# A change to a kernel

A Trainium2 kernel in Tile for eight cores. Each change is traced through the code before it is run; then its result is given, and at the end why.

## The inputs

From the reference program:

~~~python
D_MODEL = 2048
BATCH = 1
SEQ = 256
DEPTH = 1
N_META = 16
Q_BLOCK = 128
HEAD_DIM = 128
FOX_HEADS = 6
FOX_W = FOX_HEADS * HEAD_DIM
DIFF_HEADS = 4
DIFF_QK = 64
DIFF_V = 128
DIFF_W = DIFF_HEADS * DIFF_V
CONV_CH = 768
CONV_WIDTH = 31
MIX_W = FOX_W + DIFF_W + CONV_CH
D_FF = 5632
FFN_CONV = 3
EPS = 1e-6
SUBLN_EPS = 1e-5
FOX_SCALE = HEAD_DIM ** -0.5
DIFF_SCALE = DIFF_QK ** -0.5
O_FQ = 0
O_FK = O_FQ + FOX_W
O_FV = O_FK + FOX_W
O_FF = O_FV + FOX_W
O_DQ = O_FF + FOX_HEADS
O_DK = O_DQ + DIFF_HEADS * 2 * DIFF_QK
O_DV = O_DK + DIFF_HEADS * 2 * DIFF_QK
O_CG = O_DV + DIFF_W
N_IN = O_CG + 2 * CONV_CH
kernel_name = "hymba_fox_conformer_diffattn_block"
_drawn_inputs = setup_float32
def setup_float32(seed: int = 0) -> dict:
    key = jax.random.key(0)
    ks = jax.random.split(key, 24)
    f32 = jnp.float32
    def nrm(k, shape, scale):
        return jax.random.normal(k, shape, f32) * scale
    def gain(k, shape):
        return 1.0 + 0.05 * jax.random.normal(k, shape, f32)
    return {
        "x": nrm(ks[0], (BATCH, SEQ, D_MODEL), 1.0),
        "meta_tokens": nrm(ks[1], (N_META, D_MODEL), 1.0),
        "w_in": nrm(ks[2], (DEPTH, D_MODEL, N_IN), D_MODEL ** -0.5),
        "b_f": nrm(ks[3], (DEPTH, FOX_HEADS), 0.1),
        "lam_q1": nrm(ks[4], (DEPTH, DIFF_QK), 0.1),
        "lam_k1": nrm(ks[5], (DEPTH, DIFF_QK), 0.1),
        "lam_q2": nrm(ks[6], (DEPTH, DIFF_QK), 0.1),
        "lam_k2": nrm(ks[7], (DEPTH, DIFF_QK), 0.1),
        "g_sub": gain(ks[8], (DEPTH, DIFF_V)),
        "w_dw": nrm(ks[9], (DEPTH, CONV_WIDTH, CONV_CH), CONV_WIDTH ** -0.5),
        "b_dw": nrm(ks[10], (DEPTH, CONV_CH), 0.02),
        "ln_g": gain(ks[11], (DEPTH, CONV_CH)),
        "ln_b": nrm(ks[12], (DEPTH, CONV_CH), 0.02),
        "w_out": nrm(ks[13], (DEPTH, MIX_W, D_MODEL), MIX_W ** -0.5),
        "w_gate": nrm(ks[14], (DEPTH, D_MODEL, D_FF), D_MODEL ** -0.5),
        "w_up": nrm(ks[15], (DEPTH, D_MODEL, D_FF), D_MODEL ** -0.5),
        "w_ffn_conv": nrm(ks[16], (DEPTH, FFN_CONV, D_FF), FFN_CONV ** -0.5),
        "w_down": nrm(ks[17], (DEPTH, D_FF, D_MODEL), D_FF ** -0.5),
        "g_pre_mix": gain(ks[18], (DEPTH, D_MODEL)),
        "g_post_mix": gain(ks[19], (DEPTH, D_MODEL)),
        "g_pre_ffn": gain(ks[20], (DEPTH, D_MODEL)),
        "g_post_ffn": gain(ks[21], (DEPTH, D_MODEL)),
    }
def setup_float32(seed=0):
    import zlib
    import numpy as np
    out = dict(_drawn_inputs(seed))
    spreads = {}
    factors = {'lam_k1': 3.619, 'lam_q2': 3.831, 'b_dw': 3.338, 'ln_b': 6.34}
    for name, (base, spread) in spreads.items():
        noise = np.random.default_rng([zlib.crc32(name.encode()), seed]).standard_normal(out[name].shape)
        drawn = base * np.exp(spread * noise) if base else spread * noise
        out[name] = __import__('jax').numpy.asarray(drawn.astype(out[name].dtype))
    for name, factor in factors.items():
        out[name] = (out[name] * factor).astype(out[name].dtype)
    return out
def setup_inputs():
    return {k: jnp.asarray(v).astype(jnp.bfloat16) for k, v in setup_float32(0).items()}
~~~

## The kernel

This version passes the check below. Parts that the changes do not touch are left out, as marked.

~~~python
from contextlib import ExitStack
import concourse.bass as bass
import concourse.tile as tile
from concourse import mybir
AX = ("core_a", "core_b", "hbm")
BF = mybir.dt.bfloat16
F32 = mybir.dt.float32
A = mybir.AluOpType
AF = mybir.ActivationFunctionType
XAX = mybir.AxisListType.X
ET = mybir.EngineType
FOX_SCALE = 128.0 ** -0.5
DIFF_SCALE = 0.125
NEG = -1.0e30
LAM_INIT = 0.2
GROUP = [list(range(8))]
def input_shard_spec():
    return {
        "w_out": (None, AX, None),
        "w_gate": (None, None, AX),
        "w_up": (None, None, AX),
        "w_ffn_conv": (None, None, AX),
        "w_down": (None, AX, None),
    }
class InOrder:
    def __init__(self, tc, engine):
        self.tc, self.engine, self.last = tc, engine, None
        self.info = mybir.DependencyInfo(mybir.DependencyClass.NoSync, mybir.DependencyReason.DATA)
    def __getattr__(self, name):
        call = getattr(self.engine, name)
        def issue(*args, **kwargs):
            made = call(*args, **kwargs)
            if self.last is not None:
                self.tc.add_manual_dep(made.ins, self.last.ins.name, self.info, reason="order")
            self.last = made
            return made
        return issue
def kernel(tc, ins, outs):
    nc = tc.nc
    gp = InOrder(tc, nc.gpsimd)
    dv = InOrder(tc, nc.vector)
# ... lines 42 to 49 left out
    dep_order = mybir.DependencyInfo(mybir.DependencyClass.NoSync, mybir.DependencyReason.DATA)
    def after(a, b, info=dep_sync):
        tc.add_manual_dep(a.ins, b.ins.name, info, reason="order")
        return a
    def preload(name, prev):
        p = nc.scalar.preload_act_table_set(name)
        return after(p, prev, dep_order)
    def warm(dst, lhsT, rhs, n, prev):
        for _ in range(n):
            prev = after(nc.tensor.matmul(dst, lhsT=lhsT, rhs=rhs, start=True, stop=True), prev, dep_order)
        return prev
# ... lines 61 to 63 left out
    with tc.sbuf_pool(name="big", bufs=1) as big:
        T = lambda shape, dt, name: big.tile(shape, dt, name=name)
# ... lines 66 to 68 left out
        wo = T([128, 2, 2048], BF, "wo")
        wg = T([128, 16, 704], BF, "wg")
        wu = T([128, 16, 704], BF, "wu")
        wd = T([128, 6, 2048], BF, "wd")
        vt = T([128, 128], BF, "vt")
        vdw = T([62, 128], BF, "vdw")
# ... lines 75 to 80 left out
        gpost = T([128, 256], BF, "gpost")
        ident = T([128, 128], BF, "ident")
        ones = T([128, 128], BF, "ones")
        eps = T([128, 2], F32, "eps")
        onesf = T([128, 128], F32, "onesf")
        Q4 = T([128, 128], F32, "Q4")
        J = T([128, 8, 16], BF, "J")
# ... lines 88 to 90 left out
        xnT = T([128, 16, 272], BF, "xnT")
        vT = T([128, 128], F32, "vT")
        hT = T([128, 16, 33], F32, "hT")
        yT = T([128, 2, 8, 33], BF, "yT")
        comb = T([128, 16, 128], BF, "comb")
        stat = T([1, 2, 258], F32, "stat")
        rstat = T([8, 2, 258], F32, "rstat")
        recv = T([128, 2, 8, 8, 33], BF, "recv")
        send = T([128, 2, 8, 8, 33], BF, "send")
        agS = T([128, 2, 8, 33], BF, "agS")
        every = T([128, 2, 8, 8, 33], BF, "every")
        rsS = T([128, 33], F32, "rsS")
        rsR = T([128, 8, 33], F32, "rsR")
        drecv = T([128, 2, 2048], BF, "drecv")
        fin = T([128, 2, 256], BF, "fin")
        finall = T([128, 2, 8, 256], BF, "finall")
        sm = T([128, 64], F32, "sm")
        prv = T([128, 32], F32, "prv")
        sdum = T([1, 16], F32, "sdum")
        rdum = T([8, 16], F32, "rdum")
        h2r = T([128, 2, 256], F32, "h2r")
        h2p = T([128, 2, 2, 128], BF, "h2p")
        hot = T([128, 512], BF, "hot")[:]
        xa, xb, xm, xo = wd[:, 0, :], wd[:, 1, :], wd[0:16, 2, :], wd[0:33, 3, :]
        if True:
            dma = nc.sync.dma_start
            nc.vector.memset(hot, 0.0)
            with tc.psum_pool(name="hot", bufs=1) as hp:
                hps = hp.tile([128, 512], F32, name="hps")
                for _ in range(8):
# ... lines 121 to 139 left out
            dma(out=w3[:, :, 256:258], in_=wv[:, :, bass.ds(pf, 2)])
            dma(out=bfb[:], in_=ins["b_f"][:, bass.ds(rot * 2, 2)].to_broadcast([128, 2]))
            for i, n in enumerate(("lam_q1", "lam_k1", "lam_q2", "lam_k2")):
                dma(out=vt[55 + i:56 + i, 0:64], in_=ins[n][0:1, :])
            d_w1 = [dma(out=w1[:, 8 * i:8 * i + 8], in_=wv[:, 8 * i:8 * i + 8, bass.ds(p1, 256)]) for i in range(2)]
# ... lines 145 to 153 left out
            def big_dma(**kw):
                d = dma(**kw)
                after(d, chain[-3 if len(chain) > 2 else -2])
                chain.append(d)
            big_dma(out=wo[:, 0], in_=wov[:, 0])
            dma(out=vt[16:32, :], in_=ins["g_post_mix"][0].rearrange("(c p) -> c p", p=128))
            dma(out=vt[32:48, :], in_=ins["g_pre_ffn"][0].rearrange("(c p) -> c p", p=128))
            big_dma(out=wo[:, 1], in_=wov[:, 1])
            for j in range(3):
                dma(out=vt[64 + 5 * j:69 + 5 * j, :], in_=fc[j, 0:640].rearrange("(b p) -> b p", p=128))
            dma(out=vt[79:82, 0:64], in_=fc[:, 640:704])
            big_dma(out=wg[:, 0:2], in_=wgv[:, 0:2])
            dma(out=xo[0:16, :], in_=x[bass.ds(pid * 16, 16), :])
            dma(out=xo[16:32, :], in_=x[bass.ds(pid * 16 + 128, 16), :])
            dma(out=xo[32:33, :], in_=meta[bass.ds(ge1 + 14, 1), :])
            big_dma(out=wg[:, 2:4], in_=wgv[:, 2:4])
            for i in range(2, 6):
                big_dma(out=wg[:, 2 * i:2 * i + 2], in_=wgv[:, 2 * i:2 * i + 2])
            gp.memset(ident[:], 0.0)
            gp.affine_select(out=ident[:], in_=ident[:], pattern=[[-1, 128]], compare_op=A.not_equal, fill=1.0, base=0, channel_multiplier=1)
            gp.memset(ones[:], 1.0)
            gp.memset(onesf[:], 1.0)
            gp.memset(eps[:, 0:1], 1e-6)
# ... lines 177 to 179 left out
            gp.memset(sdum[:], 0.0)
            gp.memset(J[:], 0.0)
            gp.tensor_copy(out=J[0:16], in_=ident[0:16, 0:16].unsqueeze(1).to_broadcast([16, 8, 16]))
            gp.memset(J2[:], 0.0)
            gp.tensor_copy(out=J2[0:16], in_=ident[0:16, 0:16].unsqueeze(2).to_broadcast([16, 16, 8]))
            gp.memset(yT[:, :, 2:8, 32:33], 0.0)
        with tc.collective(replica_groups=GROUP, shared_outs=[rdum[:], rstat[:], recv[:], every[:], rsR[:], drecv[:], finall[:]], sems=13) as cc:
            s_st, s_a0, s_a1, s_ag0, s_ag1, s_rs, s_d0, s_d1, s_d2, s_f0, s_f1, s_x, s_f2 = cc.sems
            typ = ge3 + ge5
            def prep(arm, pps, tags, dg=None, wT=None, hb=None):
                turn = [0]
                def xtile(shape, dt, name):
                    t = tags[turn[0] % len(tags)]
                    turn[0] += 1
                    return pps.tile(shape, dt, name=name, tag=t, bufs=1 if t in ("pt", "x") else 2)
                if True:
                    junk, junk2 = (send[:, i].rearrange("p s c t -> p (s c t)")[:, 0:2048] for i in range(2))
                    vgT, Qm = prv[:, 0:16], prv[:, 16:32]
                    gp.memset(Qm, 1.0)
                    gp.affine_select(out=Qm, in_=Qm, pattern=[[-8, 16]], compare_op=A.is_ge, fill=0.0, base=0, channel_multiplier=1)
                    gp.affine_select(out=Qm, in_=Qm, pattern=[[8, 16]], compare_op=A.is_ge, fill=0.0, base=7, channel_multiplier=-1)
                    pvb = xtile([128, 16], BF, "pvb")
                    pe.transpose(pvb[:], vg[:], ident[:16, :16])
                    dv.tensor_copy(vgT, pvb[:])
                    tiles = ((xa, 128, 16), (xb, 128, 144), (xm, 16, 0))
                    def xtr(i, q, per, eng):
                        xt, n, off = tiles[i]
                        ps = xtile([128, per, n], BF, "xps")
                        for k in range(per):
                            c = q * per + k
                            pe.transpose(ps[:, k, :], xt[:n, 128 * c:128 * c + 128], ident[:n, :n])
                        if eng == "dv":
                            dv.tensor_tensor(out=xnT[:, q * per:(q + 1) * per, off:off + n], in0=ps[:], in1=vgT[:, q * per:(q + 1) * per].unsqueeze(2).to_broadcast([128, per, n]), op=A.mult)
                        else:
                            for k in range(per):
                                c = q * per + k
                                ac.activation(out=xnT[:, c, off:off + n], in_=ps[:, k, :], func=AF.Identity, scale=vgT[:, c:c + 1])
# ... lines 217 to 222 left out
                    def hot(n):
                        for _ in range(n):
                            pe.matmul(hb[:], lhsT=ident[:], rhs=xa[:, 0:512], start=True, stop=True)
# ... lines 226 to 238 left out
                    hot(2)
                    ac.activation(out=junk[:, 0:256], in_=xm2[:], func=AF.Square, accum_out=sm[:, 3:4])
                    ac.activation(out=junk, in_=xa, func=AF.Square, accum_out=sm[:, 0:1])
                    dv.tensor_tensor_reduce(out=junk2, in0=xb, in1=xb, scale=1.0, scalar=0.0, op0=A.mult, op1=A.add, accum_out=sm[:, 1:2])
                    def finish_norm():
                        pv, p16, pq = hb[:, 0:16], hb[:, 16:32], hb[:, 128:256]
                        pe.matmul(pv[0:16, 0:1], lhsT=Qm, rhs=sm[:, 3:4], start=True, stop=True)
                        Jf = J2[:].rearrange("p a b -> p (a b)")
                        pe.matmul(pq, lhsT=Jf, rhs=Jf, start=True, stop=True)
                        pe.matmul(p16, lhsT=J[:].rearrange("p a b -> p (a b)"), rhs=ident[:, 0:16], start=True, stop=True)
                        ac.copy(out=sm[:16, 2:3], in_=pv[0:16, 0:1])
                        ac.activation(out=sm[:, 4:7], in_=sm[:, 0:3], func=AF.Ln, scale=1.0 / 2048, bias=eps[:, 0:1])
                        ac.activation(out=rcol[:], in_=sm[:, 4:7], func=AF.Exp, scale=-0.5)
                        if arm == 2:
                            ac.preload_act_table_set("silu_and_others")
                        dv.tensor_copy(Q4[:], pq)
                        dv.tensor_copy(P16[:], p16)
                        for i, (xt, n, off) in enumerate(tiles):
                            dv.tensor_scalar(out=dgf[:n, i, :n], in0=ident[:n, :n], scalar1=rcol[:n, i:i + 1], scalar2=None, op0=A.mult)
                return finish_norm
            def w_out_stage(arm):
                consts()
                with tc.psum_pool(name="wps", bufs=4) as pp:
                    for c in range(16):
                        ps = pp.tile([128, 8, 33], F32, name="wo", tag="wo")
                        for k in range(2):
                            nc.tensor.matmul(ps[:], lhsT=wo[:, k, 128 * c:128 * c + 128], rhs=yT[:, k, :, :], start=(k == 0), stop=(k == 1))
                        if c % 2:
                            nc.vector.tensor_copy(send[:, c // 8, :, c % 8, :], ps[:])
                        else:
                            tl = nc.scalar.copy(out=send[:, c // 8, :, c % 8, :], in_=ps[:])
                        if c == 7:
                            cc.remote_dma_broadcast_einops(recv[:, 0], send[:, 0], remote_sem=s_a0, rearrange="R p S c t -> S p R c t")
                        if c == 15:
                            cc.remote_dma_broadcast_einops(recv[:, 1], send[:, 1], remote_sem=s_a1, rearrange="R p S c t -> S p R c t")
                    if arm == 2:
                        preload("natural_log_exp_and_others", tl)
            def mid(arm):
                with tc.sbuf_pool(name="md", bufs=1) as sb, tc.psum_pool(name="mps", bufs=4) as pp:
                    L = lambda shape, dt, name: sb.tile(shape, dt, name=name)
                    px = pp.tile([128, 16, 34], BF, name="px", tag="px", bufs=1)
                    for c in range(16):
                        tm = nc.tensor.transpose(px[:, c, 0:33], xo[:, 128 * c:128 * c + 128], ident[:33, :33])
                    nc.vector.tensor_copy(hT[:], px[:, :, 0:33])
                    dm = pp.tile([128, 512], F32, name="dm", tag="dm", bufs=1)
                    def wm(n, prev):
                        return warm(dm[:], ident[:], wo[:, 0, 0:512], n, prev)
                    tm = wm((8, 3, 0)[arm], tm)
                    mg = L([128, 16, 33], F32, "mg")
                    mgg = L([128, 16, 33], F32, "mgg")
                    hgT = L([128, 16, 33], F32, "hgT")
                    sq = L([128, 16, 33], BF, "sq")
                    sq2 = L([128, 16, 33], BF, "sq2")
                    rs = L([128, 33], F32, "rs")
                    h2 = L([128, 16, 33], F32, "h2")
                    gg = L([128, 16], F32, "gg")
                    nc.vector.tensor_tensor(out=gg[:], in0=vT[:, 16:32], in1=vT[:, 32:48], op=A.mult)
                    gp.tensor_tensor(out=hgT[:], in0=hT[:], in1=vT[:, 32:48].unsqueeze(2).to_broadcast([128, 16, 33]), op=A.mult)
                    pss = pp.tile([128, 512], F32, name="pss", tag="pss", bufs=1)[:, 0:33]
                    rds = []
                    bc8 = lambda v: v.unsqueeze(2).to_broadcast([128, 8, 33])
                    rsb = rs[:].unsqueeze(1).to_broadcast([128, 8, 33])
                    halves = (slice(0, 8), slice(8, 16))
                    for hf in range(2):
                        cs = halves[hf]
                        cc.wait_inc((s_a0, s_a1)[hf], 16, acquire=[recv[:, hf]])
                        ps = pp.tile([128, 8, 33], F32, name="rd", tag="wo")
                        rds.append(ps)
                        for s in range(8):
                            mm = nc.tensor.matmul(ps[:], lhsT=ident[:], rhs=recv[:, hf, s], start=(s == 0), stop=(s == 7))
                            if s == 0:
                                after(mm, tm, dep_order)
                        nc.scalar.activation(out=sq[:, cs, :], in_=ps[:], func=AF.Square)
                        dv.tensor_tensor(out=mgg[:, cs, :], in0=ps[:], in1=bc8(gg[:, cs]), op=A.mult)
                        dv.tensor_tensor(out=mg[:, cs, :], in0=ps[:], in1=bc8(vT[:, 16 + 8 * hf:24 + 8 * hf]), op=A.mult)
                        for c in range(8):
                            tm = after(nc.tensor.matmul(pss, lhsT=ones[:], rhs=sq[:, 8 * hf + c, :], start=(hf == 0 and c == 0), stop=(hf == 1 and c == 7)), mm, dep_order)
                        if hf == 0:
                            tm = wm((4, 4, 1)[arm], tm)
                    tm = wm(11, tm)
                    nc.scalar.activation(out=rs[:], in_=pss, func=AF.Ln, scale=1.0 / 2048, bias=eps[:, 0:1])
                    nc.scalar.activation(out=rs[:], in_=rs[:], func=AF.Exp, scale=-0.5)
                    for hf in range(2):
                        cs = halves[hf]
                        dv.tensor_tensor(out=mgg[:, cs], in0=mgg[:, cs], in1=rsb, op=A.mult)
                        dv.tensor_tensor(out=agS[:, hf], in0=mgg[:, cs], in1=hgT[:, cs], op=A.add)
                        cc.remote_dma_broadcast_einops(every[:, hf], agS[:, hf], remote_sem=(s_ag0, s_ag1)[hf], repeat="R p c t -> S p R c t")
                    for hf, eng in ((0, gp), (1, dv)):
                        cs = halves[hf]
                        eng.tensor_tensor(out=mg[:, cs], in0=mg[:, cs], in1=rsb, op=A.mult)
                        eng.tensor_tensor(out=h2[:, cs], in0=mg[:, cs], in1=hT[:, cs], op=A.add)
                        nc.scalar.activation(out=sq2[:, cs], in_=h2[:, cs], func=AF.Square)
                    pss2 = pp.tile([128, 512], F32, name="pss2", tag="pss", bufs=1)[:, 0:33]
                    for c in range(16):
                        mm = nc.tensor.matmul(pss2, lhsT=ones[:], rhs=sq2[:, c, :], start=(c == 0), stop=(c == 15))
                        if c == 0:
                            after(mm, tm, dep_order)
                    tm = wm(3, mm)
                    nc.scalar.activation(out=rsS[:], in_=pss2, func=AF.Ln, scale=1.0 / 2048, bias=eps[:, 0:1])
                    tl = nc.scalar.activation(out=rsS[:], in_=rsS[:], func=AF.Exp, scale=-0.5)
                    cc.remote_dma_broadcast_einops(rsR[:], rsS[:], remote_sem=s_rs, repeat="R p t -> S p R t")
                    preload("silu_and_others", tl)
                    for t in range(2):
                        for b in range(2):
                            dv.tensor_copy(h2p[:, t, b].rearrange("p (i j) -> p j i", j=8), h2[:, b::2, 16 * t:16 * t + 16])
                    ph = pp.tile([128, 2, 256], F32, name="ph", tag="wo")
                    for t in range(2):
                        for b in range(2):
                            tm = after(nc.tensor.matmul(ph[:, t, 128 * b:128 * b + 128], lhsT=h2p[:, t, b], rhs=ident[:], start=True, stop=True), tm, dep_order)
                    dv.tensor_copy(h2r[:], ph[:])
                    return tm
            def conv_send():
                return cc.remote_dma_broadcast_einops(rstat[:], stat[:], remote_sem=s_st, rearrange=None, repeat="R p a f -> S (R p) a f")
            def proj_ws(pool, w, h, tag):
                ps = pool.tile([128, 272], F32, name="pj", tag=tag)
                for c in range(16):
                    pe.matmul(ps[:], lhsT=w[:, c, 128 * h:128 * h + 128], rhs=xnT[:, c, :], start=(c == 0), stop=(c == 15))
                return ps
            def make_R(pool, tag):
                rp = pool.tile([128, 272], F32, name="rp", tag=tag, bufs=1 if tag == "pt" else 2)
                for i, (n, off) in enumerate(((128, 16), (128, 144), (16, 0))):
                    pe.matmul(rp[:, off:off + n], lhsT=onesf[:n, :], rhs=dgf[:n, i, :n], start=True, stop=True)
                nc.scalar.copy(out=Rb[:], in_=rp[:])
            def vec_T(pool, tag):
                pv = pool.tile([128, 128], BF, name="pv2", tag=tag, bufs=1 if tag == "pt" else 2)
                pe.transpose(pv[:], vt[:], ident[:])
                dv.tensor_copy(vT[:], pv[:])
            def wg_rest(prev):
                for i in range(6, 8):
                    after(dma(out=wg[:, 2 * i:2 * i + 2], in_=wgv[:, 2 * i:2 * i + 2]), prev)
            def attention(fox):
                conv_send()
                with tc.sbuf_pool(name="at", bufs=1) as sb, tc.psum_pool(name="aps", bufs=2) as pp:
                    L = lambda shape, dt, name: sb.tile(shape, dt, name=name)
                    hb = pp.tile([128, 512], F32, name="hb", tag="hb", bufs=1)
                    finish_norm = prep(0 if fox else 1, pp, ("pt", "sA", "sB", "sA", "sB"), hb=hb)
                    nm = 1 if fox else 2
                    nmap = 2 * nm
                    PM = 128
# ... lines 378 to 381 left out
                    E = L([128, 4], BF, "E")
# ... lines 383 to 390 left out
                    if fox:
                        U = L([128, 3, 272], BF, "U")
# ... lines 393 to 427 left out
                    if fox:
                        for i, (n, off) in enumerate(toks):
                            ps = pp.tile([128, 258], F32, name="pv", tag="sB")
# ... lines 431 to 439 left out
                    def v_tile(i):
                        n, off = toks[i]
                        ps = pp.tile([128, 256], BF, name="vtr", tag="sB")
                        for h in range(2):
                            pe.transpose(ps[:n, 128 * h:128 * h + 128], vTs[:, h, off:off + n], ident[:])
                        nc.scalar.mul(out=vs[:n, i, :], in_=ps[:n, :], mul=rcol[:n, i:i + 1])
# ... lines 446 to 461 left out
                    def lambdas():
                        pl = pp.tile([128, 2], F32, name="pl", tag="sB")
                        nc.vector.tensor_tensor(out=lam[0:64, 0:2], in0=vT[0:64, 55:59:2], in1=vT[0:64, 56:60:2], op=A.mult)
                        pe.matmul(pl[:], lhsT=onesf[0:64, :], rhs=lam[0:64, 0:2], start=True, stop=True)
                        nc.scalar.activation(out=lam[:, 2:4], in_=pl[:], func=AF.Exp)
                        nc.vector.tensor_tensor(out=nlam[:], in0=lam[:, 3:4], in1=lam[:, 2:3], op=A.subtract)
                        nc.vector.tensor_scalar(out=nlam[:], in0=nlam[:], scalar1=-LAM_INIT, scalar2=None, op0=A.add)
                        for i in (1, 3):
                            nc.vector.tensor_copy(coefM[32 * i:32 * i + 32, :], nlam[32 * i:32 * i + 32, :])
                        nc.vector.tensor_scalar(out=gs8[:], in0=vT[:, 54:55], scalar1=1.0 - LAM_INIT, scalar2=None, op0=A.mult)
                    for h in range(2):
                        ps = proj_ws(pp, w1, h, "sA")
                        if h == 0:
                            wg_rest(pe.last)
                            vec_T(pp, "pt")
                            if not fox:
                                v_tile(0)
                                v_tile(1)
                        elif not fox:
                            v_tile(2)
                        if fox:
                            nc.vector.scalar_tensor_tensor(out=qT[:, h, 0, :], in0=ps[:], scalar=FOX_SCALE, in1=Rb[:], op0=A.mult, op1=A.mult)
                            gp.tensor_copy(out=qM[:, h, 32 * h:32 * h + 2], in_=qT[:, h, 0, 14:16])
                        else:
                            for m in range(2):
                                P = slice(64 * m, 64 * m + 64)
                                i = 2 * h + m
                                nc.vector.scalar_tensor_tensor(out=qT[P, h, m, :], in0=ps[P, :], scalar=DIFF_SCALE, in1=Rb[P, :], op0=A.mult, op1=A.mult)
                                gp.tensor_copy(out=qM[P, i, 32 * i:32 * i + 2], in_=qT[P, h, m, 14:16])
                    if fox:
                        pc = pp.tile([128, 272], F32, name="pc", tag="pt", bufs=1)
                        ui = (1, 2, 0)
                        for n in range(6):
                            i, w = n // 2, n % 2
                            pe.matmul(pc[:], lhsT=lfx[:, i, w, :], rhs=U[:, ui[i], :], start=(n == 0), stop=(n == 5))
                        nc.scalar.copy(out=Crow[0:2, :], in_=pc[0:2, :])
                        nc.vector.tensor_tensor(out=Crow[32:34, :], in0=pc[0:2, :], in1=Crow[0:2, :], op=A.subtract)
                    ptM = L([128, 2, 258], BF, "ptM")
# ... lines 500 to 504 left out
                    def scores(g):
# ... lines 506 to 508 left out
                        ps = pp.tile([128, 2, 512 if blk == 0 else 256], F32, name="S", tag=tag)
# ... lines 510 to 517 left out
                    def smax(g, ps):
                        blk, hs = groups[g]
                        nk = 272 if blk == 0 else 144
                        u = sb.tile([128, 3, 2], F32, name="u", bufs=4)
                        e = sb.tile([128, 2, 272], BF, name="e", bufs=4)
                        nc.vector.reduce_max(out=u[:, 0, :], in_=ps[:, :, :nk], axis=XAX, negate=True)
                        for i in range(2):
                            nc.scalar.activation(out=e[:, i, :nk], in_=ps[:, i, :nk], func=AF.Exp, bias=u[:, 0, i:i + 1], accum_out=u[:, 1, i:i + 1])
                        return u, e
                    def norm(u):
                        dg = sb.tile([128, 2, 128], BF, name="dg", bufs=4)
                        nc.vector.reciprocal(u[:, 2, :], u[:, 1, :])
                        for i in range(2):
                            (gp if i else nc.vector).tensor_scalar(out=dg[:, i, :], in0=ident[:], scalar1=u[:, 2, i:i + 1], scalar2=c2[:, i:i + 1], op0=A.mult, op1=A.mult)
                        return dg
                    def heat(n):
                        for _ in range(n):
                            pe.matmul(hb[:, 0:256], lhsT=ident[:], rhs=wo[:, 0, 0:256], start=True, stop=True)
# ... lines 536 to 542 left out
                    psm = pp.tile([128, 512], F32, name="psm", tag="pt", bufs=1)
# ... lines 544 to 561 left out
                    pm = pp.tile([128, 4], F32, name="pm", tag="pt", bufs=1)
# ... lines 563 to 565 left out
                    def pv(h, parts):
                        pM = pp.tile([128, 512], F32, name="pM", tag="sB")
                        pAB = pp.tile([128, 384], F32, name="pAB", tag="sA")
# ... lines 569 to 580 left out
                    def pvo(h):
                        o = pp.tile([128, 512], F32, name="o", tag="sA")
                        hs = slice(128 * h, 128 * h + 128)
                        pe.matmul(o[:, 0:258], lhsT=vs[:, 2, hs], rhs=ptM[:, h, :], start=True, stop=False)
                        pe.matmul(o[:, 2:258], lhsT=vs[:, 0, hs], rhs=ptA[:, h, :], start=False, stop=False)
                        pe.matmul(o[:, 130:258], lhsT=vs[:, 1, hs], rhs=ptB[:, h, :], start=False, stop=True)
                        return o
                    def fin_head(h, o):
# ... lines 589 to 594 left out
                        else:
                            sq = sb.tile([128, 258], BF, name="sq", bufs=2)
                            rs = sb.tile([128, 258], F32, name="rs", bufs=2)
                            nc.scalar.activation(out=sq[:], in_=o[:, 0:258], func=AF.Square)
                            pn = pp.tile([128, 258], F32, name="pn", tag="sB")
# ... lines 600 to 621 left out
                    heat(6 if fox else 14)
                cc.wait_inc(s_st, 16, acquire=[rstat[:]])
            def conv():
                with ExitStack() as ctx:
                    sb = ctx.enter_context(tc.sbuf_pool(name="cv", bufs=1))
                    dg = sb.tile([128, 62, 128], BF, name="dg")
                    wT = sb.tile([128, 62], BF, name="wT")
                    with tc.psum_pool(name="cps", bufs=2) as pp:
                        hb = pp.tile([128, 512], F32, name="hb", tag="hb", bufs=1)
                        finish_norm = prep(2, pp, ("x", "a", "g", "a", "g"), dg, wT, hb)
                        L = lambda shape, dt, name: sb.tile(shape, dt, name=name)
# ... lines 633 to 636 left out
                        ND = 6
# ... lines 638 to 656 left out
                        st = pp.tile([128, 2, 512], F32, name="st", tag="st", bufs=1)
                        def conv_mm(h, part):
                            if part == 0:
                                pcs.append(pp.tile([128, 258], F32, name="pc", tag="g"))
                            for j in (range(ND, 18), range(18, 31))[part]:
                                pe.matmul(pcs[h][:], lhsT=dg[:, 31 * h + j, :], rhs=up[:, h, 14 + j:14 + j + 258], start=(j == ND), stop=(j == 30))
                        def conv_dve():
                            for j in range(ND):
                                for h in range(2):
                                    src, w = up[:, h, 14 + j:14 + j + 258], wTf[:, 31 * h + j:31 * h + j + 1]
                                    if j == 0:
                                        dv.tensor_scalar(out=acc[:, h, :], in0=src, scalar1=w, scalar2=None, op0=A.mult)
                                    else:
                                        dv.scalar_tensor_tensor(out=acc[:, h, :], in0=src, scalar=w, in1=acc[:, h, :], op0=A.mult, op1=A.add)
                        def conv_bias(h):
                            dv.tensor_scalar(out=acc[:, h, :], in0=acc[:, h, :], scalar1=vT[:, 48 + h:49 + h], scalar2=None, op0=A.add)
                        def conv_post(h, pc):
                            dv.scalar_tensor_tensor(out=u2[:, h, :], in0=pc[:], scalar=0.5, in1=acc[:, h, :], op0=A.mult, op1=A.add)
                            dv.tensor_tensor(out=sq[:, h, :], in0=u2[:, h, :], in1=u2[:, h, :], op=A.mult)
                        def conv_stat(h):
                            pe.matmul(st[:, 0, 0:258], lhsT=ones[:], rhs=u2[:, h, :], start=(h == 0), stop=(h == 1))
                            return pe.matmul(st[:, 1, 0:258], lhsT=ones[:], rhs=sq[:, h, :], start=(h == 0), stop=(h == 1))
                        pcs = []
                        conv_dve()
                        conv_mm(0, 0)
                        vec_T(pp, "a")
                        conv_bias(0)
                        conv_bias(1)
                        conv_mm(0, 1)
                        conv_post(0, pcs[0])
                        conv_mm(1, 0)
                        conv_mm(1, 1)
                        conv_stat(0)
                        conv_post(1, pcs[1])
                        cm = conv_stat(1)
                        nc.vector.tensor_copy(stat[:, 0], st[0:1, 0, 0:258])
                        nc.scalar.copy(out=stat[:, 1], in_=st[0:1, 1, 0:258])
                        wms = warm(hb[:], ident[:], wo[:, 0, 0:512], 4, cm)
                        conv_send()
                        cc.wait_inc(s_st, 16, acquire=[rstat[:]])
                        pmn = pp.tile([128, 258], F32, name="pmn", tag="a")
                        pe2 = pp.tile([128, 258], F32, name="pe2", tag="a")
                        m1 = nc.tensor.matmul(pmn[:], lhsT=M8[:], rhs=rstat[:, 0, :], start=True, stop=True)
                        m2 = after(nc.tensor.matmul(pe2[:], lhsT=M8[:], rhs=rstat[:, 1, :], start=True, stop=True), m1, dep_order)
                        after(m1, wms, dep_order)
                        wms = warm(hb[:], ident[:], wo[:, 0, 0:512], 12, m2)
                        wg_rest(m2)
                        va = L([128, 258], F32, "va")
                        d = L([128, 2, 258], F32, "d")
                        nc.scalar.activation(out=va[:], in_=pmn[:], func=AF.Square)
                        dv.tensor_tensor(out=va[:], in0=pe2[:], in1=va[:], op=A.subtract)
                        dv.tensor_scalar(out=va[:], in0=va[:], scalar1=0.0, scalar2=None, op0=A.max)
                        nc.scalar.activation(out=va[:], in_=va[:], func=AF.Ln, bias=eps[:, 0:1])
                        tl = nc.scalar.activation(out=va[:], in_=va[:], func=AF.Exp, scale=-0.5)
                        preload("silu_and_others", tl)
                        dy = L([128, 2, 8, 33], F32, "dy")
                        gp.memset(dy[:, :, 2:8, 32:33], 0.0)
                        for h in range(2):
                            dv.tensor_tensor(out=d[:, h, :], in0=u2[:, h, :], in1=pmn[:], op=A.subtract)
                        for h in range(2):
                            dv.tensor_tensor(out=dy[:, h, 0:2, 32], in0=d[:, h, 0:2], in1=va[:, 0:2], op=A.mult)
                            dv.tensor_tensor(out=dy[:, h, :, 0:32].rearrange("p r (t i) -> p t r i", t=2), in0=d[:, h, 2:258].rearrange("p (t r i) -> p t r i", t=2, r=8), in1=va[:, 2:258].rearrange("p (t r i) -> p t r i", t=2, r=8), op=A.mult)
                            tl = nc.scalar.activation(out=yT[:, h], in_=dy[:, h], func=AF.Silu, scale=vT[:, 50 + h:51 + h], bias=vT[:, 52 + h:53 + h])
            def consts():
                gp.memset(Sm[:], 0.0)
                for j in range(8):
                    gp.tensor_copy(out=Sm[:, j, :, j], in_=P16[:])
                gp.tensor_copy(out=comb[:, :, 0:64], in_=wg[:, :, 640:704])
            def tail(tm):
                nat = lambda v: v.rearrange("p (t r i) -> p t r i", t=2, r=8)
                sl33 = lambda v: v[:, :, 0:32].rearrange("p r (t i) -> p t r i", t=2)
                cc.wait_inc(s_x, 16, acquire=[rdum[:]])
                for hf in range(2):
                    cc.wait_inc((s_ag0, s_ag1)[hf], 16, acquire=[every[:, hf]])
                cc.wait_inc(s_rs, 16, acquire=[rsR[:]])
                with tc.sbuf_pool(name="ff", bufs=2) as sb, tc.psum_pool(name="fps", bufs=2) as pp:
                    act = sb.tile([128, 6, 256], BF, name="act", bufs=1)
                    dsend = sb.tile([128, 2, 2048], BF, name="dsend", bufs=1)
                    slb = sb.tile([128, 6, 256], F32, name="slb", bufs=1)
                    gp.memset(act[64:128, 5, :], 0.0)
                    def gate_post(b, pg):
                        P = 64 if b == 5 else 128
                        gs = sb.tile([128, 258], F32, name="gs")
# ... lines 740 to 742 left out
                        cv = sb.tile([128, 256], F32, name="cv")
# ... lines 744 to 749 left out
                    def up_post(b, pu):
                        P = 64 if b == 5 else 128
                        nc.vector.tensor_tensor(out=nat(act[:P, b, :]), in0=pu, in1=nat(slb[:P, b]), op=A.mult)
                    def block(w, b, tag, n=33):
                        ps = pp.tile([128, 8, 33], F32, name="fb", tag=tag)
                        for c in range(16):
                            lw = comb[:, c, :] if b == 5 else w[:, c, 128 * b:128 * b + 128]
                            mm = nc.tensor.matmul(ps[:, :, 0:n], lhsT=lw, rhs=every[:, c // 8, :, c % 8, 0:n], start=(c == 0), stop=(c == 15))
                            if first:
                                after(mm, first.pop(), dep_order)
                        return ps, mm
# ... lines 761 to 777 left out
                    us = sb.tile([64, 256], F32, name="us")
# ... lines 779 to 785 left out
                    def down(t, q):
                        pieces = ((512 * q, 512),) if (t, q) != (1, 3) else ((1536, 256), (1792, 256))
                        for i, (lo, w) in enumerate(pieces):
                            ps = pp.tile([128, 512], F32, name="dn", tag="dn")[:, 0:w]
                            for n, k in enumerate((0, 1, 2, 5, 3, 4)):
                                pe.matmul(ps, lhsT=act[:, k, 128 * t:128 * t + 128], rhs=wd[:, k, lo:lo + w], start=(n == 0), stop=(n == 5))
                            o = dsend[:, t, lo:lo + w]
                            if (q + i) % 2:
                                last = nc.scalar.copy(out=o, in_=ps)
                            else:
                                last = nc.vector.tensor_copy(o, ps)
                        return last
                    def exchange(t, lo, hi, sem):
                        cc.remote_dma_broadcast_einops(drecv[:, t, lo:hi], dsend[:, t, lo:hi], remote_sem=sem, rearrange="R (S p) f -> S (R p) f")
                    def reduce(t):
                        pf2 = pp.tile([128, 256], F32, name="pf2", tag="g")
                        for j in range(8):
                            pe.matmul(pf2[:], lhsT=Sm[:, j].rearrange("p a b -> p (a b)"), rhs=drecv[:, t, 256 * j:256 * j + 256], start=(j == 0), stop=(j == 7))
                        jk = sb.tile([128, 256], F32, name="jk")
                        yg = sb.tile([128, 256], F32, name="yg")
                        nc.scalar.activation(out=jk[:], in_=pf2[:], func=AF.Square, accum_out=sm[:, 16 + t:17 + t])
                        nc.vector.tensor_tensor(out=yg[:], in0=pf2[:], in1=gpost[:], op=A.mult)
                        return yg
                    def finish(t, yg, parts):
                        pq = pp.tile([128, 1], F32, name="pq", tag="u")
                        pe.matmul(pq[:], lhsT=Q4[:], rhs=sm[:, 16 + t:17 + t], start=True, stop=True)
                        nc.scalar.activation(out=sm[:, 20 + t:21 + t], in_=pq[:], func=AF.Ln, scale=1.0 / 2048, bias=eps[:, 0:1])
                        nc.scalar.activation(out=sm[:, 24 + t:25 + t], in_=sm[:, 20 + t:21 + t], func=AF.Exp, scale=-0.5)
                        for lo, hi, sem in parts:
                            nc.vector.scalar_tensor_tensor(out=fin[lo:hi, t], in0=yg[lo:hi], scalar=sm[lo:hi, 24 + t:25 + t], in1=h2r[lo:hi, t], op0=A.mult, op1=A.add)
                            cc.remote_dma_broadcast_einops(finall[lo:hi, t], fin[lo:hi, t], remote_sem=sem, repeat="R p f -> S p R f")
                    def store(t, parts):
                        for lo, hi, sem in parts:
                            cc.wait_inc(sem, 16, acquire=[finall[lo:hi, t]])
                            dma(out=ov[t, lo:hi], in_=finall[lo:hi, t])
                    p0, p1 = ((0, 128, s_f0),), ((0, 64, s_f1), (64, 128, s_f2))
                    preload("natural_log_exp_and_others", tl)
                    for q in range(4):
                        down(0, q)
# ... lines 825 to 829 left out
                    exchange(1, 1536, 2048, s_d2)
                    cc.wait_inc(s_d0, 16, acquire=[drecv[:, 0]])
                    finish(0, reduce(0), p0)
                    store(0, p0)
                    cc.wait_inc(s_d1, 16, acquire=[drecv[:, 1, 0:1536]])
                    cc.wait_inc(s_d2, 16, acquire=[drecv[:, 1, 1536:2048]])
                    finish(1, reduce(1), p1)
                    store(1, p1)
            for arm in tc.Switch(typ, 3):
                for eng in (gp, dv, ac, pe):
                    eng.last = None
                cc.remote_dma_broadcast_einops(rdum[:], sdum[:], remote_sem=s_x, repeat="R p f -> S (R p) f")
                if arm < 2:
                    attention(arm == 0)
                else:
                    conv()
                w_out_stage(arm)
                tail(mid(arm))
~~~

## The check

Each version is built for the chip and then run in the instruction-level simulator with its race detector on. The run must end, and the outputs must be finite and agree with the reference within bounds. A version can fail by a data race, a semaphore race, a deadlock, NaN or inf, wrong values, a read of memory that it has not written, or a refusal by the build. The simulator fills memory that was never written with NaN and refuses most reads of bytes that still belong to an earlier tile. Tile gives a tile its slot at its first write; tiles of one tag take their slots in the order in which the code first writes them, while other ready work may be reordered; a deadlock over slots is found when the kernel is built.

## Change 1, to the kernel above

~~~diff
--- before.py
+++ after.py
@@ -95,8 +95,11 @@
         comb = T([128, 16, 128], BF, "comb")
         stat = T([1, 2, 258], F32, "stat")
         rstat = T([8, 2, 258], F32, "rstat")
-        recv = T([128, 2, 8, 8, 33], BF, "recv")
-        send = T([128, 2, 8, 8, 33], BF, "send")
+        CUT = (slice(0, 10), slice(10, 16))
+        recv = [T([128, 8, c.stop - c.start, 33], BF, "recv%d" % c.start) for c in CUT]
+        send = [T([128, 8, c.stop - c.start, 33], BF, "send%d" % c.start) for c in CUT]
+        mgt = T([128, 16, 33], F32, "hgT")
+        ggt = T([128, 16], F32, "gg")
         agS = T([128, 2, 8, 33], BF, "agS")
         every = T([128, 2, 8, 8, 33], BF, "every")
         rsS = T([128, 33], F32, "rsS")
@@ -111,6 +114,7 @@
         h2r = T([128, 2, 256], F32, "h2r")
         h2p = T([128, 2, 2, 128], BF, "h2p")
         hot = T([128, 512], BF, "hot")[:]
+        hot2 = wd[:, 4:6, :]
         xa, xb, xm, xo = wd[:, 0, :], wd[:, 1, :], wd[0:16, 2, :], wd[0:33, 3, :]
         if True:
             dma = nc.sync.dma_start
@@ -183,7 +187,7 @@
             gp.memset(J2[:], 0.0)
             gp.tensor_copy(out=J2[0:16], in_=ident[0:16, 0:16].unsqueeze(2).to_broadcast([16, 16, 8]))
             gp.memset(yT[:, :, 2:8, 32:33], 0.0)
-        with tc.collective(replica_groups=GROUP, shared_outs=[rdum[:], rstat[:], recv[:], every[:], rsR[:], drecv[:], finall[:]], sems=13) as cc:
+        with tc.collective(replica_groups=GROUP, shared_outs=[rdum[:], rstat[:], recv[0][:], recv[1][:], every[:], rsR[:], drecv[:], finall[:]], sems=13) as cc:
             s_st, s_a0, s_a1, s_ag0, s_ag1, s_rs, s_d0, s_d1, s_d2, s_f0, s_f1, s_x, s_f2 = cc.sems
             typ = ge3 + ge5
             def prep(arm, pps, tags, dg=None, wT=None, hb=None):
@@ -193,7 +197,7 @@
                     turn[0] += 1
                     return pps.tile(shape, dt, name=name, tag=t, bufs=1 if t in ("pt", "x") else 2)
                 if True:
-                    junk, junk2 = (send[:, i].rearrange("p s c t -> p (s c t)")[:, 0:2048] for i in range(2))
+                    junk, junk2 = hot2[:, 0], hot2[:, 1]
                     vgT, Qm = prv[:, 0:16], prv[:, 16:32]
                     gp.memset(Qm, 1.0)
                     gp.affine_select(out=Qm, in_=Qm, pattern=[[-8, 16]], compare_op=A.is_ge, fill=0.0, base=0, channel_multiplier=1)
@@ -262,59 +266,51 @@
                     for c in range(16):
                         ps = pp.tile([128, 8, 33], F32, name="wo", tag="wo")
                         for k in range(2):
-                            nc.tensor.matmul(ps[:], lhsT=wo[:, k, 128 * c:128 * c + 128], rhs=yT[:, k, :, :], start=(k == 0), stop=(k == 1))
+                            mw = nc.tensor.matmul(ps[:], lhsT=wo[:, k, 128 * c:128 * c + 128], rhs=yT[:, k, :, :], start=(k == 0), stop=(k == 1))
                         if c % 2:
-                            nc.vector.tensor_copy(send[:, c // 8, :, c % 8, :], ps[:])
+                            nc.vector.tensor_copy(send[c // 10][:, :, c % 10, :], ps[:])
                         else:
-                            tl = nc.scalar.copy(out=send[:, c // 8, :, c % 8, :], in_=ps[:])
-                        if c == 7:
-                            cc.remote_dma_broadcast_einops(recv[:, 0], send[:, 0], remote_sem=s_a0, rearrange="R p S c t -> S p R c t")
+                            tl = nc.scalar.copy(out=send[c // 10][:, :, c % 10, :], in_=ps[:])
+                        if c == 9:
+                            cc.remote_dma_broadcast_einops(recv[0][:], send[0][:], remote_sem=s_a0, rearrange="R p S c t -> S p R c t")
                         if c == 15:
-                            cc.remote_dma_broadcast_einops(recv[:, 1], send[:, 1], remote_sem=s_a1, rearrange="R p S c t -> S p R c t")
+                            cc.remote_dma_broadcast_einops(recv[1][:], send[1][:], remote_sem=s_a1, rearrange="R p S c t -> S p R c t")
                     if arm == 2:
                         preload("natural_log_exp_and_others", tl)
-            def mid(arm):
+                return mw
+            def mid(arm, last):
                 with tc.sbuf_pool(name="md", bufs=1) as sb, tc.psum_pool(name="mps", bufs=4) as pp:
                     L = lambda shape, dt, name: sb.tile(shape, dt, name=name)
-                    px = pp.tile([128, 16, 34], BF, name="px", tag="px", bufs=1)
-                    for c in range(16):
-                        tm = nc.tensor.transpose(px[:, c, 0:33], xo[:, 128 * c:128 * c + 128], ident[:33, :33])
-                    nc.vector.tensor_copy(hT[:], px[:, :, 0:33])
                     dm = pp.tile([128, 512], F32, name="dm", tag="dm", bufs=1)
                     def wm(n, prev):
                         return warm(dm[:], ident[:], wo[:, 0, 0:512], n, prev)
-                    tm = wm((8, 3, 0)[arm], tm)
+                    tm = wm((3, 1, 1)[arm], last)
                     mg = L([128, 16, 33], F32, "mg")
                     mgg = L([128, 16, 33], F32, "mgg")
-                    hgT = L([128, 16, 33], F32, "hgT")
+                    hgT, gg = mgt, ggt
                     sq = L([128, 16, 33], BF, "sq")
                     sq2 = L([128, 16, 33], BF, "sq2")
                     rs = L([128, 33], F32, "rs")
                     h2 = L([128, 16, 33], F32, "h2")
-                    gg = L([128, 16], F32, "gg")
-                    nc.vector.tensor_tensor(out=gg[:], in0=vT[:, 16:32], in1=vT[:, 32:48], op=A.mult)
-                    gp.tensor_tensor(out=hgT[:], in0=hT[:], in1=vT[:, 32:48].unsqueeze(2).to_broadcast([128, 16, 33]), op=A.mult)
                     pss = pp.tile([128, 512], F32, name="pss", tag="pss", bufs=1)[:, 0:33]
-                    rds = []
-                    bc8 = lambda v: v.unsqueeze(2).to_broadcast([128, 8, 33])
                     rsb = rs[:].unsqueeze(1).to_broadcast([128, 8, 33])
                     halves = (slice(0, 8), slice(8, 16))
-                    for hf in range(2):
-                        cs = halves[hf]
-                        cc.wait_inc((s_a0, s_a1)[hf], 16, acquire=[recv[:, hf]])
-                        ps = pp.tile([128, 8, 33], F32, name="rd", tag="wo")
-                        rds.append(ps)
-                        for s in range(8):
-                            mm = nc.tensor.matmul(ps[:], lhsT=ident[:], rhs=recv[:, hf, s], start=(s == 0), stop=(s == 7))
-                            if s == 0:
+                    for hf, cs in enumerate(CUT):
+                        n = cs.stop - cs.start
+                        cc.wait_inc((s_a0, s_a1)[hf], 16, acquire=[recv[hf][:]])
+                        ps = pp.tile([128, n, 33], F32, name="rd", tag="wo")
+                        for r in range(8):
+                            mm = nc.tensor.matmul(ps[:], lhsT=ident[:], rhs=recv[hf][:, r], start=(r == 0), stop=(r == 7))
+                            if r == 0:
                                 after(mm, tm, dep_order)
                         nc.scalar.activation(out=sq[:, cs, :], in_=ps[:], func=AF.Square)
-                        dv.tensor_tensor(out=mgg[:, cs, :], in0=ps[:], in1=bc8(gg[:, cs]), op=A.mult)
-                        dv.tensor_tensor(out=mg[:, cs, :], in0=ps[:], in1=bc8(vT[:, 16 + 8 * hf:24 + 8 * hf]), op=A.mult)
-                        for c in range(8):
-                            tm = after(nc.tensor.matmul(pss, lhsT=ones[:], rhs=sq[:, 8 * hf + c, :], start=(hf == 0 and c == 0), stop=(hf == 1 and c == 7)), mm, dep_order)
+                        bcn = lambda v: v.unsqueeze(2).to_broadcast([128, n, 33])
+                        dv.tensor_tensor(out=mgg[:, cs, :], in0=ps[:], in1=bcn(gg[:, cs]), op=A.mult)
+                        dv.tensor_tensor(out=mg[:, cs, :], in0=ps[:], in1=bcn(vT[:, 16 + cs.start:16 + cs.stop]), op=A.mult)
+                        for c in range(cs.start, cs.stop):
+                            tm = after(nc.tensor.matmul(pss, lhsT=ones[:], rhs=sq[:, c, :], start=(c == 0), stop=(c == 15)), mm, dep_order)
                         if hf == 0:
-                            tm = wm((4, 4, 1)[arm], tm)
+                            tm = wm(1, tm)
                     tm = wm(11, tm)
                     nc.scalar.activation(out=rs[:], in_=pss, func=AF.Ln, scale=1.0 / 2048, bias=eps[:, 0:1])
                     nc.scalar.activation(out=rs[:], in_=rs[:], func=AF.Exp, scale=-0.5)
@@ -363,6 +359,13 @@
                 pv = pool.tile([128, 128], BF, name="pv2", tag=tag, bufs=1 if tag == "pt" else 2)
                 pe.transpose(pv[:], vt[:], ident[:])
                 dv.tensor_copy(vT[:], pv[:])
+            def own_tokens(pool, tag, bufs):
+                px = pool.tile([128, 16, 34], BF, name="px", tag=tag, bufs=bufs)
+                for c in range(16):
+                    pe.transpose(px[:, c, 0:33], xo[:, 128 * c:128 * c + 128], ident[:33, :33])
+                nc.scalar.copy(out=hT[:], in_=px[:, :, 0:33])
+                gp.tensor_tensor(out=ggt[:], in0=vT[:, 16:32], in1=vT[:, 32:48], op=A.mult)
+                gp.tensor_tensor(out=mgt[:], in0=hT[:], in1=vT[:, 32:48].unsqueeze(2).to_broadcast([128, 16, 33]), op=A.mult)
             def wg_rest(prev):
                 for i in range(6, 8):
                     after(dma(out=wg[:, 2 * i:2 * i + 2], in_=wgv[:, 2 * i:2 * i + 2]), prev)
@@ -479,6 +482,8 @@
                                 v_tile(1)
                         elif not fox:
                             v_tile(2)
+                        if h == 1:
+                            own_tokens(pp, "pt", 1)
                         if fox:
                             nc.vector.scalar_tensor_tensor(out=qT[:, h, 0, :], in0=ps[:], scalar=FOX_SCALE, in1=Rb[:], op0=A.mult, op1=A.mult)
                             gp.tensor_copy(out=qM[:, h, 32 * h:32 * h + 2], in_=qT[:, h, 0, 14:16])
@@ -684,6 +689,7 @@
                         conv_bias(1)
                         conv_mm(0, 1)
                         conv_post(0, pcs[0])
+                        own_tokens(pp, "a", 2)
                         conv_mm(1, 0)
                         conv_mm(1, 1)
                         conv_stat(0)
@@ -709,7 +715,7 @@
                         nc.scalar.activation(out=va[:], in_=va[:], func=AF.Ln, bias=eps[:, 0:1])
                         tl = nc.scalar.activation(out=va[:], in_=va[:], func=AF.Exp, scale=-0.5)
                         preload("silu_and_others", tl)
-                        dy = L([128, 2, 8, 33], F32, "dy")
+                        dy = th[:].rearrange("p h t -> p (h t)")[:, 0:528].rearrange("p (h r t) -> p h r t", h=2, r=8)
                         gp.memset(dy[:, :, 2:8, 32:33], 0.0)
                         for h in range(2):
                             dv.tensor_tensor(out=d[:, h, :], in0=u2[:, h, :], in1=pmn[:], op=A.subtract)
@@ -843,5 +849,4 @@
                     attention(arm == 0)
                 else:
                     conv()
-                w_out_stage(arm)
-                tail(mid(arm))
+                tail(mid(arm, w_out_stage(arm)))
~~~

### Trace

1. The diff, hunk by hunk:
   - `recv` and `send` become lists of two tiles, cut at chunk 10. `mgt` and `ggt` join the pool `big`.
   - `hot2 = wd[:, 4:6, :]` is a new view, and `junk`, `junk2` move onto it.
   - `shared_outs` lists `recv[0][:]` and `recv[1][:]`.
   - `w_out_stage` sends after c == 9 and c == 15, and returns `mw`.
   - `mid` takes `last`, loses the `px` transposes, the `hT` copy and the `gg`/`hgT` products, and reduces by `CUT`. Warm-up counts change.
   - `own_tokens` is new. It is called in attention on tag "pt" at h == 1, and in conv on tag "a" after `conv_post(0, ...)`.
   - `dy` becomes a view of `th`. The last line passes `w_out_stage(arm)` into `mid`.

2. Send indices. For c = 0, `send[0][:, :, 0, :]`; for c = 9, `send[0][:, :, 9, :]`; for c = 10, `send[1][:, :, 0, :]`; for c = 15, `send[1][:, :, 5, :]`. Shapes are [128, 8, 10, 33] and [128, 8, 6, 33]. Each chunk is written before its send. The einops pattern "R p S c t -> S p R c t" has the same rank as before, with c = 10 or 6. The bytes are 5280 + 3168 = 8448, equal to the old 2·8·8·33·2 = 8448.

3. Semaphores. `s_a0` and `s_a1` each still get one broadcast, and `cc.wait_inc((s_a0, s_a1)[hf], 16, acquire=[recv[hf][:]])` follows the same pairing. `recv` lives in `big`, outside the Switch, so its address does not depend on the arm. No other printed line names `recv` or `send`.

4. Reduction in `mid`. For hf = 0, n = 10 and `ps` is [128, 10, 33] fp32, 1320 bytes. For hf = 1, n = 6, 792 bytes. Both fit a 2 KiB bank, and 330 columns are below 512. The r loop starts at 0 and stops at 7. The `pss` group starts at c == 0 and stops at c == 15 over 0..9 then 10..15, and the warm matmuls between go to `dm`, another bank. So no second start clears its bits. `vT[:, 16 + cs.start:16 + cs.stop]` gives 16:26 and 26:32; `gg[:, cs]` gives 0:10 and 10:16. Later `mgg[:, cs]` by `halves` crosses the cut, but both parts are written by then. The 8-chunk broadcast `rsb` is used only with `halves`.

5. `mid` start. `warm(dm..., last)` follows `mw` by a NoSync edge. Can `dm` land on a bank of the closed `wps` pool that a copy still reads? That slot is released only by the copy, which depends on `mw` or earlier matmuls and on nothing in `mid`; the first write waits, and no cycle forms. Counts (3, 1, 1) are never zero. Banks: dm 1, pss 1, wo 4, so 6 of 8.

6. Who writes `hT`, `mgt`, `ggt` before `mid`? `own_tokens` runs once in each arm. In attention `if h == 1:` comes after `vec_T(pp, "pt")` at h == 0. In conv it comes after `vec_T(pp, "a")`. So `vT[:, 16:48]` is written, from `vt` rows 16:48 loaded in the preamble. `xo` rows 0:33 are loaded by three preamble DMAs. `hT` comes from `nc.scalar.copy` of `px`. All are read under the same names in `mid`.

7. Operand legality in `own_tokens`. The two `gp.tensor_tensor` calls read `vT` and `hT`, both SBUF; the Trainium skill, on PSUM, forbids that engine any PSUM operand, and here the PSUM read is on ScalarE, which may read any dtype. The transposes write 33 bf16 at a pitch of 34. The same skill page states that an odd count zeroes the half-word after the last element; that is column 33, which the copy skips. The start of row c is 68c bytes, a multiple of 4.

8. Slot cycle on "pt", one buffer? First writes run pv2, px, then pc (fox) or psm. pv2 is freed by `dv.tensor_copy(vT[:], pv[:])`, queued before. px is freed by the ScalarE copy, which needs only the transposes. The transposes wait for `xo`, whose DMAs sit in the preamble ahead of `wg_rest`, so no DMA in front of them waits on later TensorE work. The gp order puts `ggt`, `mgt` before the h == 1 copies into `qM`; those products need only `vT` and `hT`. No loop closes.

9. Slot cycle on "a", two buffers? px takes the slot of the tile before pv2. Such a tile comes from prep or from the hidden projection lines; within the printed lines the next users are `pmn` and `pe2`, after px is copied out. The hidden readers feed `up`, which `conv_dve()` already reads in both halves earlier in the code. This closes as far as printed.

10. `junk` on `wd[:, 4]` and `wd[:, 5]`. Does it clobber loaded weights? `xa`, `xb`, `xm`, `xo` hold blocks 0..3, and 4 and 5 are disjoint from them. The load of `wd` is in a hidden line. The printed preamble loads only `wo` and part of `wg` as large weights; a load traced after `prep` is ordered behind `junk` by the tracked write. A load traced before it would be overwritten, but no printed line shows one.

11. Rows 64:128 of `wd[:, 5]` lie beyond the 704 rows of w_down. `down` multiplies them by `act[64:128, 5, :]`, memset to 0. `junk2` puts finite squares there, and finite times 0 adds nothing. An earlier zeroing overwritten by `junk2` does no harm.

12. `dy` on `th`. It needs 528 elements per partition, 2·8·33. The definition of `th` is in a hidden line of conv; a width of 272 per half gives 544. Is `th` read again after? The `up` tile is complete before `conv_mm(0, 0)`, and no later printed line reads `th`. The gp memset at columns 32 of r = 2..7 waits for earlier readers by tracking. Element coverage: r = 0, 1 column 32 by dv, r = 2..7 column 32 by memset, columns 0:32 by the rearranged multiply. All are written before Silu.

13. Space. `big` grows by 2112 + 64 = 2176 bytes. `mid` loses the same, conv loses `dy`, 2112, so conv grows by about 64. Attention and the tail grow by 2176. Hidden tiles prevent a total.

14. Removed block. The transposes of `xo` in `mid` also held back the later load of `wd[:, 3]`; the transposes in `own_tokens` now carry that read, earlier in the program. The wait for `hT` in `h2 = mg + hT` now goes to ScalarE.

15. Weighing. No printed line yields a fault. The riskiest new access is the `junk` write into `wd[:, 4:6]`, closed by the printed loads, none of which touches `wd` before `prep`, and by the zero of `act[64:128, 5, :]`. The remaining doubts are the hidden shape of `th` and SBUF room. The forecast is that the version passes.

Verdict before the run: it passes the check (chance of passing: 73 in 100).

### Result

The version passed the check.

## Why change 1 passed

A near version deadlocked:

~~~text
concourse.bass_interp.DeadlockException: Deadlock detected!
Tile recv_137 (needed by I-228, InstRemoteDMABroadcastHostgenTriggerAnt from kernel.py::190) is waiting for a slot of tag 'recv' (without tag= or offset=, a tile's tag is its name) of pool 'big' (bufs=1); all of that tag's slots are held by recv_136.
If the tiles on a line above must be live at the same time, raise bufs= for their tag or give some of them another tag.
Core 0, ins I-230, BassTileSwitchBlock from kernel.py::844 deadlocked waiting for instruction I-228, InstRemoteDMABroadcastHostgenTriggerAnt from kernel.py::190 to complete in instruction I-230
[cut]
~~~

From that version to this one:

~~~diff
--- before.py
+++ after.py
@@ -97,6 +97,6 @@
         rstat = T([8, 2, 258], F32, "rstat")
         CUT = (slice(0, 10), slice(10, 16))
-        recv = [T([128, 8, c.stop - c.start, 33], BF, "recv") for c in CUT]
-        send = [T([128, 8, c.stop - c.start, 33], BF, "send") for c in CUT]
+        recv = [T([128, 8, c.stop - c.start, 33], BF, "recv%d" % c.start) for c in CUT]
+        send = [T([128, 8, c.stop - c.start, 33], BF, "send%d" % c.start) for c in CUT]
         mgt = T([128, 16, 33], F32, "hgT")
         ggt = T([128, 16], F32, "gg")
@@ -716,5 +716,5 @@
                         tl = nc.scalar.activation(out=va[:], in_=va[:], func=AF.Exp, scale=-0.5)
                         preload("silu_and_others", tl)
-                        dy = L([128, 2, 8, 33], F32, "dy")
+                        dy = th[:].rearrange("p h t -> p (h t)")[:, 0:528].rearrange("p (h r t) -> p h r t", h=2, r=8)
                         gp.memset(dy[:, :, 2:8, 32:33], 0.0)
                         for h in range(2):
~~~

The easiest place to break was the new pair of list comprehensions in pool `big`, which has `bufs=1`. A tile's tag is its name unless `tag=` or `offset=` is given, and `T` passes only `name=name`. Two tiles made in one comprehension therefore share one slot unless their names differ. The lines that keep them apart are `"recv%d" % c.start` and `"send%d" % c.start`, which give `recv0`, `recv10`, `send0` and `send10`: four tags, four slots.

The near version named both receive tiles "recv". Its message says that `recv_137`, needed by a remote broadcast, waits for a slot of tag 'recv' held by `recv_136`. Both must be live together: both stand in `shared_outs`, and `mid` waits on and reads `recv[0]` and then `recv[1]`. The broadcast I-228 comes from line 190, the `with tc.collective(` line that lists both tiles in `shared_outs`, ahead of the switch at line 844. The holder is still to be read inside that switch, by `mid`, so its slot cannot be freed before the switch runs, and the switch waits for the broadcast. The rule comes from the message and is stated in it. The near version also lacked the `dy` view of `th`; the message does not mention it, and it likely plays no part.

That deadlock arose while the build resolved slots; no chip result is shown (not run).

The trace in hindsight. The forecast was right, but no step tested the deciding point, the names of the paired tiles. Step 2 recounted bytes (5280 + 3168 = 8448, correct) and step 3 placed `recv` in `big`; neither asked about tags with `bufs=1`. Step 13's byte sums hold: 2112 + 64 = 2176.

Step 14's "The transposes of `xo` in `mid` also held back the later load of `wd[:, 3]`" cannot be checked on the printed lines, because the `wd` load is left out; nothing shows it false. Step 15 is false in "none of which touches `wd` before `prep`": `xo` is `wd[0:33, 3, :]`, and three printed preamble DMAs write it. What holds is that no printed load touches `wd[:, 4:6]`. Step 10 is also short in "loads only `wo` and part of `wg`", since the printed `d_w1` line loads `w1`, which is not part of `wd`. Steps 9, 10 and 12 rested on left-out lines: the earlier tiles of tag "a", the `wd` load, and the shape of `th`. The pass settles those for the simulator: the `junk` writes, the `th` view of 528 elements, and the SBUF room all held.

To carry over. When one tile is split into several made in a loop or comprehension in a pool with `bufs=1`, check that each gets its own name or tag, or that `bufs=` is raised for their tag, if they must be live together.
